# A change to a kernel

A Trainium2 kernel in raw Bass for eight cores. Each change is traced through the code before it is run; then its result is given, and at the end why.

## The inputs

From the reference program:

~~~python
D_MODEL = 2048
BATCH = 2
SEQ = 8192
DEPTH = 1
D_CONV = D_MODEL // 2
CONV_K = 31
D_SGU = D_MODEL // 2
SGU_GROUPS = 8
SGU_HEAD = D_SGU // SGU_GROUPS
CHUNK = 128
D_FF = 5632
FFN_K = 3
N_MOD = 6
D_IN = 2 * D_CONV + 2 * D_SGU + 2 * D_MODEL
EPS = 1e-6
def setup_inputs(seed: int = 0) -> dict:
    key = jax.random.key(seed)
    ks = jax.random.split(key, 24)
    L, D = DEPTH, D_MODEL
    n = lambda k, shape, s: jax.random.normal(k, shape, jnp.float32) * s
    return {
        "x": n(ks[0], (BATCH, SEQ, D), 1.0),
        "c": n(ks[1], (BATCH, D), 1.0),
        "w_ada": n(ks[2], (L, D, N_MOD * D), 0.5 * D ** -0.5),
        "b_ada": n(ks[3], (L, N_MOD * D), 0.01),
        "norm1_g": 1.0 + n(ks[4], (L, D), 0.02),
        "w_in": n(ks[5], (L, D, D_IN), D ** -0.5),
        "b_in": n(ks[6], (L, D_IN), 0.01),
        "conv_dw_w": n(ks[7], (L, CONV_K, D_CONV), CONV_K ** -0.5),
        "conv_dw_b": n(ks[8], (L, D_CONV), 0.01),
        "conv_ln_g": 1.0 + n(ks[9], (L, D_CONV), 0.02),
        "conv_ln_b": n(ks[10], (L, D_CONV), 0.01),
        "w_conv_out": n(ks[11], (L, D_CONV, D), D_CONV ** -0.5),
        "sgu_ln_g": 1.0 + n(ks[12], (L, D_SGU), 0.02),
        "sgu_ln_b": n(ks[13], (L, D_SGU), 0.01),
        "w_spatial": n(ks[14], (L, SGU_GROUPS, CHUNK, CHUNK), CHUNK ** -0.5),
        "b_spatial": 1.0 + n(ks[15], (L, SGU_GROUPS, CHUNK), 0.01),
        "w_sgu_out": n(ks[16], (L, D_SGU, D), D_SGU ** -0.5),
        "w_out": n(ks[17], (L, D, D), D ** -0.5),
        "norm2_g": 1.0 + n(ks[18], (L, D), 0.02),
        "w_up": n(ks[19], (L, D, 2 * D_FF), D ** -0.5),
        "ffn_dw_w": n(ks[20], (L, FFN_K, 2 * D_FF), FFN_K ** -0.5),
        "ffn_dw_b": n(ks[21], (L, 2 * D_FF), 0.01),
        "w_down": n(ks[22], (L, D_FF, D), D_FF ** -0.5),
        "final_g": 1.0 + n(ks[23], (D,), 0.02),
    }
~~~

## The kernel

This version passes the check below. Parts that the changes do not touch are left out, as marked.

~~~python
import numpy as np
from contextlib import ExitStack
import concourse.bass as bass
import concourse.mybir as mybir
from concourse.bass_utils import run_bass_kernel_spmd
F32 = mybir.dt.float32
BF16 = mybir.dt.bfloat16
AF = mybir.ActivationFunctionType
ALU = mybir.AluOpType
D = 2048
KC = 16
DC = 1024
CC = 8
CONV_K = 31
HALO = CONV_K - 1
EPS = 1e-6
NCORES = 8
SLOT_E = 4096
# ... lines 19 to 25 stand in the diff
    o = 0
# ... lines 27 to 30 left out
class Stretch:
    def __init__(self, h0, width, skip, glu0, own, ulens):
        self.h0, self.W = h0, width
        self.m0, self.M = skip, width - skip
        self.glu0, self.A = glu0, width - glu0
# ... lines 36 to 54 stand in the diff
        self.TM = 768
        self.nslot = 6
        self.ntmp = 5
        self.ndt = 3
# ... lines 59 to 66 left out
        self.at = {}
    def put(self, key, freed):
        b = self.i
        self.at[key] = (b, self.freed[b])
        self.freed[b] = freed
        self.i = (b + 1) % self.n
class Tally:
    def __init__(self, nc, st, known):
        self.nc, self.st, self.known = nc, st, known
# ... lines 76 to 80 left out
    def did(self, name, *key, by=1):
        self.n[name] = self.n.get(name, 0) + by
        self.seen[(name,) + key] = self.n[name]
        return self.sem(name), by
    def ev(self, name, *key):
        if self.known and (name,) + key not in self.known:
            raise KeyError((name,) + key)
        return self.sem(name), self.known.get((name,) + key, 1)
# ... lines 89 to 93 left out
    lo = hh * cfg.HK
# ... lines 95 to 105 left out
def plan_buffers(cfg):
    bank, tmp, dt, xb = Ring(8), Ring(cfg.ntmp), Ring(cfg.ndt), Ring(cfg.nxs)
# ... lines 108 to 115 left out
    def stats(t, which):
        for s in range(2):
            bank.put(("ms", t, which, s), ("std", t, which, s))
# ... lines 119 to 125 left out
    for t in range(n_st):
# ... lines 127 to 134 left out
        for vh in range(2):
            for n in range(cfg.st[t].chunks):
# ... lines 137 to 144 stand in the diff
                bank.put(("umm", t, g, s), ("ug", t, g, s))
                tmp.put(("gu", t, g, s), ("ub", t, g, s))
            for s in range(2):
# ... lines 148 to 156 stand in the diff
                bank.put(("gb", t, j, s), ("sb", t, j, s))
                bank.put(("ga", t, j, s), ("sa", t, j, s))
# ... lines 159 to 196 left out
def _build(cfg, known):
    FC, HK, TM, NTOK, NOUT = cfg.FC, cfg.HK, cfg.TM, cfg.NTOK, cfg.NOUT
    ST = cfg.st
    NST = len(ST)
    nc = bass.Bass("TRN2", target_bir_lowering=False, dynamic_dma_scratch_size=8192)
    voff, NV = vec_layout(cfg)
    BANK, TMP, DT, XS = plan_buffers(cfg)
    def din(name, shape):
        return nc.dram_tensor(name, list(shape), F32, kind="ExternalInput").ap()
    xd = din("xT", [128, KC, NTOK])
    vecs_d = din("vecs", [128, NV])
    bvbc_d = din("bvbc", [128, 1024])
# ... lines 209 to 215 stand in the diff
    w_so_d = din("w_so", [8, 128, SLOT_E // 2])
    w_out_d = din("w_out", [8, 128, SLOT_E])
# ... lines 218 to 221 left out
    with ExitStack() as st:
        def sb(name, shape, dt):
            return st.enter_context(nc.sbuf_tensor(name, list(shape), dt))
        T_ = Tally(nc, st, known)
# ... lines 226 to 242 stand in the diff
        wsp = G[:, 0:1024]
        bsp = G[:, 1024:2048]
# ... lines 245 to 267 stand in the diff
        banks = [st.enter_context(nc.psum_tensor(f"bank{i}", [128, 512], F32)) for i in range(8)]
        def V(name, j):
            o, _ = voff[name]
            return vecs[:, o + j:o + j + 1]
# ... lines 272 to 275 left out
        def bk(*key):
            return banks[BANK[key][0]]
        def tm(*key):
            return tmps[TMP[key][0]]
# ... lines 280 to 282 left out
            return ev(f"xs{XS[key][0]}", *key)
# ... lines 284 to 290 stand in the diff
        def _(pool):
            order = []
            held = [None] * cfg.nslot
            def load(pieces, until):
# ... lines 295 to 297 left out
                for at, src, n in pieces:
                    pool.dma_start(out=slots[s][:, at:at + n], in_=src).then_inc(
# ... lines 300 to 302 left out
            def ada(t, blocks):
                if t == 0:
# ... lines 305 to 311 stand in the diff
                    if j % 2 == 0:
                        load([(0, w_in_d[4 + j // 2], full)], ("gat", t, j + 1, 1))
# ... lines 314 to 341 left out
        def _(sp):
# ... lines 343 to 347 left out
            sp.dma_start(out=vecs[:], in_=vecs_d).then_inc(*did("c_vecs", by=16))
            for q in range(4):
                sp.dma_start(out=x[:, 4 * q:4 * q + 4, :], in_=xd[:, 4 * q:4 * q + 4, 0:TM]).then_inc(
                    *did(f"xin{q}", by=16))
            sp.dma_start(out=maskT, in_=mask_d).then_inc(*did("c_mask", by=16))
            sp.dma_start(out=wsp, in_=wsp_d).then_inc(*did("c_wsp", by=16))
            sp.dma_start(out=bsp, in_=bsp_d).then_inc(*did("c_bsp", by=16))
# ... lines 355 to 360 stand in the diff
                    sp.wait_ge(*ev("bfull_out"))
                    sp.dma_start(out=bvbc, in_=bvbc_d).then_inc(*did("bvbc", t, by=16))
                    sp.dma_start(out=bfull, in_=bfull_d).then_inc(*did("bfin", t, by=16))
                    p = ST[t - 1]
                    for q in range(4):
                        sp.wait_ge(*ev("fin", t - 1, 4 * q + 3))
# ... lines 367 to 372 stand in the diff
                if t + 1 < NST:
                    n_ = ST[t + 1]
# ... lines 375 to 385 left out
        def _(pe):
# ... lines 387 to 393 left out
            def bank(*key):
                b, freed = BANK[key]
                if freed:
                    pe.wait_ge(*ev(*freed))
                return banks[b]
            def mm(psap, pairs):
                n = len(pairs)
                for i, (l, r) in enumerate(pairs):
                    ins = pe.matmul(psap, lhsT=l, rhs=r, start=(i == 0), stop=(i == n - 1))
                return ins
# ... lines 404 to 412 left out
            def stats(t, which, src, cols, squared, halves=(0, 1)):
                for s in halves:
                    c0, n = cols[s]
                    b_ = bank("ms", t, which, s)
                    pe.wait_ge(*ev(*squared))
                    mm(b_[:, :n], [(onesD[:], src[:, k, c0:c0 + n]) for k in range(KC)]).then_inc(
                        *did("ms", t, which, s))
            pe.wait_ge(*ev("ones1"))
            for half in range(2):
                b_ = bank("wsum", half)
                pe.wait_ge(*ev("wsb", half * 4 + 3))
                for gg in range(4):
                    g = half * 4 + gg
                    ins = mm(b_[:, gg * 128:(gg + 1) * 128], [(ones1[:], wsb[:, g, :])])
# ... lines 427 to 433 stand in the diff
                for j in range(CC):
# ... lines 435 to 450 left out
                for vh in range(2):
                    wv = [wv256(slot()), wv256(slot())]
                    for n in range(s_.chunks):
                        b_ = bank("vmm", t, vh, n)
                        for bb in range(2):
                            ins = mm(b_[:, bb * 256:(bb + 1) * 256],
# ... lines 457 to 474 stand in the diff
                        wu = wv256(slot())
                    c = slice((g % 2) * 128, (g % 2 + 1) * 128)
                    for s, (c0, n) in enumerate(s_.uls):
                        lo = s_.m0 + c0
                        mm(bank("umm", t, g, s)[:, :n], [(wu[:, k, c], h[:, k, lo:lo + n]) for k in range(KC)]
                           ).then_inc(*did("umm", t, g, s))
                    for s, (c0, n) in enumerate(s_.uls):
                        b_ = bank("smm", t, g, s)
                        if g == 0 and s == 0:
                            pe.wait_ge(*ev("vn", t, s_.chunks - 1))
# ... lines 485 to 509 stand in the diff
                        wgb, wga = wv256(slot()), wv256(slot())
                        wcs = slot()[:, :].rearrange("p (h k c) -> p h k c", h=2, c=256)
                    c = slice((j % 2) * 128, (j % 2 + 1) * 128)
                    for s, (c0, n) in enumerate(s_.mix):
# ... lines 514 to 521 left out
                        mm(b_[:, :n], [(wcs[:, 1, k, c], ub[:, k, c0:c0 + n]) for k in range(CC)]).then_inc(
# ... lines 523 to 530 stand in the diff
                wo = {}
                for i, (j, s) in enumerate(order):
# ... lines 533 to 539 stand in the diff
                    for k in range(KC):
# ... lines 541 to 544 left out
                    ins.then_inc(*did("omm", t, j, s))
                for hh in range(2):
                    if hh == 1 and t + 1 < NST:
                        stats(t + 1, 0, S, ST[t + 1].nrm, ("sq", t + 1, 0, KC - 1, 1))
                    wu = {}
# ... lines 550 to 556 stand in the diff
                        for half, name in ((1, "upg"), (0, "upv")):
                            b_ = bank(name, t, jf, s)
# ... lines 559 to 584 left out
        def _(act):
# ... lines 586 to 590 left out
            def std(t, which, s, c0, n):
                act.wait_ge(*ev("ms", t, which, s))
                act.activation(out=rstd[:, c0:c0 + n], in_=bk("ms", t, which, s)[:, :n], func=AF.Sqrt,
                               bias=epsT[:], scale=1.0).then_inc(*did("std", t, which, s))
            def apply(t, which, k, s, shift, lo, n):
                act.wait_ge(*ev("nt", t, which, k, s))
                act.activation(out=h[:, k, lo:lo + n], in_=dts[DT["nt", t, which, k, s][0]][:, :n],
                               func=AF.Identity, bias=MOD(shift + k), scale=1.0).then_inc(
                    *did("h", t, which, k, s))
# ... lines 600 to 613 left out
            for t, s_ in enumerate(ST):
# ... lines 615 to 627 left out
                nT = s_.chunks
# ... lines 629 to 644 stand in the diff
                        act.wait_ge(*ev("umm", t, g, s))
# ... lines 646 to 665 stand in the diff
                        act.wait_ge(*ev("gb", t, j, s))
                        act.activation(out=sb_[:, :n], in_=bk("gb", t, j, s)[:, :n], func=AF.Sigmoid,
                                       bias=V("b_gb", j), scale=1.0).then_inc(*did("sb", t, j, s))
                        sa = tmp("sa", t, j, s)
                        act.wait_ge(*ev("ga", t, j, s))
                        act.activation(out=sa[:, :n], in_=bk("ga", t, j, s)[:, :n], func=AF.Sigmoid,
                                       bias=V("b_ga", j), scale=1.0).then_inc(*did("sa", t, j, s))
# ... lines 673 to 679 stand in the diff
                    act.wait_ge(*ev("x1", t, j, s))
# ... lines 681 to 687 stand in the diff
                        for half, name, o in ((1, "upg", "og"), (0, "upv", "ov")):
                            o_ = tmp(o, t, jf, s)
                            jj = half * FC + jf
                            act.wait_ge(*ev(name, t, jf, s))
                            act.activation(out=o_[:, :n], in_=bk(name, t, jf, s)[:, 2:n + 2], func=AF.Identity,
                                           bias=V("fdb", jj), scale=fd(jj, 2)).then_inc(*did(o + "0", t, jf, s))
# ... lines 694 to 722 left out
        def _(dve):
# ... lines 724 to 732 left out
            def scaled(t, which, k, s, src, g0, c0, n):
                d = dtmp("nt", t, which, k, s)
                dve.scalar_tensor_tensor(out=d[:, :n], in0=src, scalar=MOD(g0 + k),
                                         in1=rstd[:, c0:c0 + n], op0=ALU.mult, op1=ALU.mult).then_inc(
                    *did("nt", t, which, k, s))
            def ada(t, blocks):
                if t == 0:
                    for b in blocks:
                        dve.wait_ge(*ev("ada", b))
                        dve.tensor_tensor(out=dv[:, 2 * b:2 * b + 2], in0=bk("ada", b)[:, 0:2],
# ... lines 743 to 754 stand in the diff
                                         in1=rstd[:, 0:p.own], op0=ALU.mult, op1=ALU.mult).then_inc(
                    *did("fin", t, k))
# ... lines 757 to 763 stand in the diff
                dve.tensor_tensor(out=wsb[:, g, :], in0=wsp[:, g * 128:(g + 1) * 128], in1=maskT,
                                  op=ALU.mult).then_inc(*did("wsb", g))
# ... lines 766 to 790 left out
            for t, s_ in enumerate(ST):
                nT = s_.chunks
# ... lines 793 to 808 stand in the diff
                                    final(t - 1, n_fin)
# ... lines 810 to 812 left out
                            recip(t - 1, 2, s, c0, n)
# ... lines 814 to 820 stand in the diff
                    dve.wait_ge(*ev("yout", t - 1))
                for vh in range(2):
                    for n in range(nT):
                        dve.wait_ge(*ev("vmm", t, vh, n))
                        c = slice(vh * 512, (vh + 1) * 512)
                        dve.tensor_tensor(out=vall[:, n, c], in0=bk("vmm", t, vh, n)[:, :], in1=bvbc[:, c],
# ... lines 827 to 833 stand in the diff
                            dve.bn_stats(out=bnst[:, n - 1, 0:6], in_=vall[:, n - 1, 0:512])
# ... lines 835 to 837 left out
                dve.wait_ge(*ev("vg", t, nT - 1))
                dve.bn_stats(out=bnst[:, nT - 1, 0:6], in_=vall[:, nT - 1, 0:512])
                dve.bn_stats(out=bnst[:, nT - 1, 6:12], in_=vall[:, nT - 1, 512:1024]).then_inc(
                    *did("bns", t, nT - 1))
                dve.wait_ge(*ev("bns", t, nT - 1))
# ... lines 843 to 845 left out
                dve.reciprocal(out=bnmv[:, 0:nT, 2], in_=bnmv[:, 0:nT, 2]).then_inc(*did("vrstd", t))
                dve.wait_ge(*ev("vrstd", t))
                for n in range(nT):
# ... lines 849 to 863 stand in the diff
                        d = dtmp("t2", t, g, s)
                        b_ = bk("smm", t, g, s)
                        dve.wait_ge(*ev("smm", t, g, s))
# ... lines 867 to 875 stand in the diff
                            in0=b_[:, at:n].rearrange("p (q c) -> p q c", c=128), scalar=V("slg", g),
                            in1=bf.unsqueeze(1).broadcast_to([128, q, 128]), op0=ALU.mult, op1=ALU.add).then_inc(
                            *did("t2", t, g, s))
                        dve.wait_ge(*ev("t2", t, g, s))
                        dve.wait_ge(*ev("ug", t, g, s))
# ... lines 881 to 909 stand in the diff
                        sa, sb_ = tm("sa", t, j, s), tm("sb", t, j, s)
                        dve.wait_ge(*ev("sb", t, j, s))
                        dve.wait_ge(*ev("yb", t, j, s))
                        dve.tensor_tensor(out=sb_[:, :n], in0=sb_[:, :n], in1=bk("yb", t, j, s)[:, :n],
# ... lines 914 to 921 stand in the diff
                    ada(t, ADA_MRG.get(j, ()))
                if t == 0:
                    dve.wait_ge(*ev("mod", 39))
                    o, _ = voff["n2g"]
                    dve.scalar_tensor_tensor(out=dv[:, 112:128], in0=dv[:, 64:80], scalar=1.0,
                                             in1=vecs[:, o:o + KC], op0=ALU.add, op1=ALU.mult).then_inc(*did("g2p"))
                    dve.wait_ge(*ev("g2p"))
                order = out_order(cfg)
                for i, (j, s) in enumerate(order):
# ... lines 931 to 933 left out
# ... lines 934 to 940 stand in the diff
# ... lines 941 to 946 left out
                    dve.tensor_scalar(out=h[:, :, 0:2], in0=h[:, :, 0:2], scalar1=V("flag", 0), scalar2=None,
                                      op0=ALU.mult).then_inc(*did("hlead", t))
# ... lines 949 to 1001 left out
def _fm(v, n):
    return np.asarray(v, np.float32).reshape(n, 128).T
def prep_shared(cfg, inp):
    FC, HK, DFF = cfg.FC, cfg.HK, cfg.DFF
    f = lambda a: np.asarray(a, np.float32)
    sh = {}
# ... lines 1008 to 1019 left out
    sh["bvbc"] = np.ascontiguousarray(np.broadcast_to(b_in[3072:4096][None, :], (128, 1024)))
# ... lines 1021 to 1027 stand in the diff
        o, n = voff[name]
        assert arr.shape == (128, n), (name, arr.shape, n)
        vecs[:, o:o + n] = arr
# ... lines 1031 to 1034 left out
    put("b_agate", _fm(b_in[1024:2048], CC))
# ... lines 1036 to 1045 stand in the diff
    put("fdb", _fm(f(inp["ffn_dw_b"])[0], 2 * FC))
# ... lines 1047 to 1049 left out
def make_in_maps(cfg, inp):
    x = np.asarray(inp["x"], np.float32)
    c = np.asarray(inp["c"], np.float32)
    B, S, _ = x.shape
# ... lines 1054 to 1056 left out
    sh, voff = prep_shared(cfg, inp)
    in_maps = []
    for core in range(NCORES):
# ... lines 1060 to 1066 left out
        vecs = sh["vecs"].copy()
# ... lines 1068 to 1076 left out
def kernel(**inp):
    cfg = CFG
    x = np.asarray(inp["x"], np.float32)
    B, S, _ = x.shape
# ... lines 1081 to 1088 left out
    for core in range(NCORES):
# ... lines 1090 to 1093 left out
~~~

## The check

Each version is built for the chip and then run in the instruction-level simulator with its race detector on. The run must end, and the outputs must be finite and agree with the reference within bounds. A version can fail by a data race, a semaphore race, a deadlock, NaN or inf, wrong values, a read of memory that it has not written, or a refusal by the build. The simulator fills memory that was never written with NaN and refuses most reads of bytes that still belong to an earlier tile.

## Change 1, to the kernel above

~~~diff
--- before.py
+++ after.py
@@ -19,7 +19,7 @@
 def vec_layout(cfg):
     FC = cfg.FC
     items = [("n1g", KC), ("n2g", KC), ("fg", KC), ("b_aval", CC), ("b_agate", CC), ("b_u", CC),
-             ("b_ga", KC), ("b_gb", KC), ("cdw", CC * CONV_K), ("cdb", CC), ("clg", CC), ("clb", CC),
+             ("b_ga", KC), ("b_gb", KC), ("cdw4", CC * (CONV_K + 3) * 4), ("cdb4", 4 * CC), ("clg4", 4 * CC), ("clb4", 4 * CC),
              ("slg", CC), ("slb", CC), ("fdw", 2 * FC * 3), ("fdb", 2 * FC), ("bada", 96),
              ("flag", 1), ("cT", KC)]
     off = {}
@@ -36,19 +36,23 @@
         self.own, self.lead = own, self.M - own
         self.chunks = width // 128
         self.half = own // 2
-        self.glus = ((0, self.A // 2), (self.A // 2, self.A // 2))
+        g = -(-self.A // 8) * 4
+        self.glus = ((0, g), (g, self.A - g))
         self.mix = ((0, self.half + self.lead), (self.half + self.lead, self.half))
+        pre = self.lead - 2 if self.lead else 0
+        self.n2 = ((pre, self.mix[0][1] - pre), self.mix[1])
+        self.Q = self.M // 4
         self.nrm = ((0, width // 2), (width // 2, width // 2))
         self.uls = ((0, ulens[0]), (ulens[0], ulens[1]))
         self.fin = ((0, self.half), (self.half, self.half))
         self.h2 = 2 - self.lead
-        self.a0 = 30 - (skip - glu0)
+        self.q0 = 8 - (skip - glu0) // 4
 class Cfg:
     def __init__(self):
         self.DFF = 5632
         self.FC = self.DFF // 128
         self.HK = self.FC // 2
-        self.st = (Stretch(0, 768, 126, 96, 640, (386, 256)), Stretch(768, 768, 0, 0, 768, (384, 384)),
+        self.st = (Stretch(0, 768, 124, 92, 640, (388, 256)), Stretch(768, 768, 0, 0, 768, (384, 384)),
                    Stretch(1536, 640, 0, 0, 640, (384, 256)))
         self.NTOK = 2176
         self.NOUT = 2048
@@ -137,8 +141,9 @@
                 bank.put(("vmm", t, vh, n), ("vadd", t, vh, n))
             ada(t, ADA_V[vh])
         for j in range(CC):
-            for s in range(2):
-                bank.put(("cmm", t, j, s), ("ac", t, j, s))
+            if j % 2 == 0:
+                for r in range(4):
+                    bank.put(("cmm", t, j // 2, r), ("ac", t, j + 1, r))
             ada(t, ADA_CONV[j])
         for g in range(CC):
             for s in range(2):
@@ -148,9 +153,8 @@
                 bank.put(("smm", t, g, s), ("t2", t, g, s))
                 dt.put(("t2", t, g, s), ("ub", t, g, s))
             if g == 0:
-                for s in range(2):
-                    bank.put(("lnm", t, s), ("mean", t, s))
-                    bank.put(("lnq", t, s), ("var", t, s))
+                bank.put(("lnm", t), ("mean", t))
+                bank.put(("lnq", t), ("var", t))
             ada(t, ADA_U.get(g, ()))
         for j in range(KC):
             for s in range(2):
@@ -209,7 +213,8 @@
     bsp_d = din("bsp", [128, 1024])
     wsp_d = din("wspT", [128, 1024])
     mask_d = din("maskT", [128, 128])
-    ident_d = din("ident", [128, 128])
+    eye4_d = din("eye4", [128, 32])
+    onesp_d = din("ones_p", [128, 128])
     w_ada_d = din("w_ada", [48, 128, SLOT_E])
     w_in_d = din("w_in", [32, 128, SLOT_E])
     w_co_d = din("w_co", [8, 128, SLOT_E // 2])
@@ -226,17 +231,20 @@
         did, ev = T_.did, T_.ev
         X = sb("X", [128, KC * TM], F32)
         x = X[:, :].rearrange("p (k t) -> p k t", t=TM)
-        acb = X[:, 0:CC * TM].rearrange("p (c t) -> p c t", t=TM)
+        TQ = TM // 4
+        NG = 4 * CC
+        acb = X[:, 0:CC * TM].rearrange("p (g q) -> p g q", q=TQ)
         vall = X[:, 0:6 * 1024].rearrange("p (n c) -> p n c", c=1024)
         XB = X[:, CC * TM:].bitcast(BF16)
-        a2 = XB[:, 0:CC * TM].rearrange("p (c t) -> p c t", t=TM)
+        a2 = XB[:, 0:CC * TM].rearrange("p (c f q) -> p c f q", f=4, q=TQ)
         ub = XB[:, CC * TM:2 * CC * TM].rearrange("p (c t) -> p c t", t=TM)
-        dgs = [XB[:, i * CONV_K * 128:(i + 1) * CONV_K * 128].rearrange("p (k c) -> p k c", c=128) for i in range(3)]
+        NM = CONV_K + 3
+        DGE = NM * 128
         G = sb("G", [128, HK * TM // 2], F32)
         gbuf = G[:, :].bitcast(BF16).rearrange("p (c t) -> p c t", t=TM)
-        AW = HALO + TM
-        AWW = CC * AW // 2
-        abuf = G[:, 0:AWW].bitcast(BF16).rearrange("p (c t) -> p c t", t=AW)
+        AQ = 8 + TQ
+        AWW = CC * AQ * 2
+        abuf = G[:, 0:AWW].bitcast(BF16).rearrange("p (c f q) -> p c f q", f=4, q=AQ)
         vn = G[:, AWW:AWW + 3072].bitcast(BF16).rearrange("p (n c) -> p n c", c=1024)
         bvbc = G[:, AWW + 3072:AWW + 4096]
         bfull = G[:, AWW + 4096:AWW + 5120]
@@ -245,23 +253,31 @@
         maskT = G[:, 2048:2176]
         sq2 = G[:, HK * TM // 2 - KC * TM // 2:].bitcast(BF16).rearrange("p (k t) -> p k t", t=TM)
         h = sb("h", [128, KC, TM + 2], BF16)
-        S = sb("S", [128, KC, TM], BF16)
+        S_ = sb("S", [128, KC * TM], BF16)
+        S = S_[:, :].rearrange("p (k t) -> p k t", t=TM)
+        ac16 = S_[:, 0:CC * TM].rearrange("p (g q) -> p g q", q=TQ)
+        acsq = S_[:, CC * TM:].rearrange("p (g q) -> p g q", q=TQ)
+        a2p = ac16
+        DG_AT = (0, 1, 2, 0, 1, 0, 1, 0)
+        DG_BEFORE = (None, None, None, 0, 1, 3, 4, 5)
+        dgs = [d.rearrange("p (m f c) -> p m f c", f=4, c=32)
+               for d in (XB[:, 0:DGE], XB[:, DGE:2 * DGE], S_[:, KC * TM - DGE:])]
         slots = [sb(f"slot{i}", [128, SLOT_E], BF16) for i in range(cfg.nslot)]
-        tmps = [sb(f"tmp{i}", [128, 386], F32) for i in range(cfg.ntmp)]
-        dts = [sb(f"dt{i}", [128, 386], F32) for i in range(cfg.ndt)]
+        tmps = [sb(f"tmp{i}", [128, 388], F32) for i in range(cfg.ntmp)]
+        dts = [sb(f"dt{i}", [128, 388], F32) for i in range(cfg.ndt)]
         xs = [sb(f"xs{i}", [128, 386], F32) for i in range(cfg.nxs)]
         rstd = sb("rstd", [128, TM], F32)
-        mean = sb("mean", [128, TM], F32)
+        mean = sb("mean", [128, TQ], F32)
         vecs = sb("vecs_s", [128, NV], F32)
         dv = sb("dv", [128, 96 + 2 * KC], F32)
         wsb = sb("wsb", [128, CC, 128], BF16)
         onesD = sb("onesD", [128, 128], BF16)
-        onesC = sb("onesC", [128, 128], BF16)
+        onesP = sb("onesP", [128, 4, 32], BF16)
         ones1 = sb("ones1", [128, 128], BF16)
-        identb = sb("identb", [128, 128], BF16)
+        eye4 = sb("eye4_s", [128, 32], BF16)
         csb = sb("csb", [128, KC], BF16)
         hcar = sb("hcar", [128, KC, 2], BF16)
-        acar = sb("acar", [128, CC, HALO], BF16)
+        acar = sb("acar", [128, CC, 4, 8], BF16)
         bnst = sb("bnst", [128, 6, 12], F32)
         bnmv = sb("bnmv", [128, 6, 4], F32)
         epsT = sb("epsT", [128, 1], F32)
@@ -284,7 +300,7 @@
         def wv256(sl):
             return sl[:, :].rearrange("p (k c) -> p k c", c=256)
         o_bada = voff["bada"][0]
-        o_cdw = voff["cdw"][0]
+        o_cdw = voff["cdw4"][0]
         up0, up1 = up_order(cfg, 0), up_order(cfg, 1)
         block = st.enter_context(nc.Block())
         @block.gpsimd
@@ -305,7 +321,8 @@
                     for b in blocks:
                         load([(0, w_ada_d[b], SLOT_E)], ("ada", b))
             full, half = SLOT_E, SLOT_E // 2
-            pool.dma_start(out=identb[:], in_=ident_d).then_inc(*did("c_ident", by=16))
+            pool.dma_start(out=eye4[:], in_=eye4_d).then_inc(*did("c_eye", by=16))
+            pool.dma_start(out=onesP[:, :, :].rearrange("p f c -> p (f c)"), in_=onesp_d).then_inc(*did("onesP", by=16))
             ada(0, ADA_N1)
             for t in range(NST):
                 for j in range(CC):
@@ -355,6 +372,14 @@
             sp.dma_start(out=bvbc, in_=bvbc_d).then_inc(*did("bvbc", 0, by=16))
             sp.wait_ge(*ev("bfull", 1))
             sp.dma_start(out=bfull_d, in_=bfull).then_inc(*did("bfull_out", by=16))
+            def channels(t):
+                Q = ST[t].Q
+                for j in range(CC):
+                    for r in range(4):
+                        sp.wait_ge(*ev("a2p", t, 4 * j + r))
+                        for f in range(4):
+                            sp.dma_start(out=a2[32 * r:32 * r + 32, j, f, 0:Q],
+                                         in_=a2p[32 * f:32 * f + 32, 4 * j + r, 0:Q]).then_inc(*did("a2", t, by=16))
             for t, s_ in enumerate(ST):
                 if t > 0:
                     sp.wait_ge(*ev("dmm", t - 1, 1, KC - 1, 1))
@@ -367,6 +392,7 @@
                         sp.dma_start(out=yd[:, 4 * q:4 * q + 4, p.h0 + p.W - p.own - 128:p.h0 + p.W - 128],
                                      in_=x[:, 4 * q:4 * q + 4, p.lead:p.lead + p.own]).then_inc(
                             *did("yout", t - 1, by=16))
+                channels(t)
                 for j, s in out_order(cfg):
                     c0, n = s_.mix[s]
                     xload(("res", t, j, s), j, s_.h0 + s_.m0 + c0, n)
@@ -427,7 +453,6 @@
                 ins.then_inc(*did("wsum", half))
             pe.wait_ge(*ev("csb"))
             ada(0, ADA_N1[:8])
-            pe.wait_ge(*ev("onesC"))
             stats(0, 0, S, ST[0].nrm, ("sq", 0, 0, KC - 1))
             ada(0, ADA_N1[8:])
             for t, s_ in enumerate(ST):
@@ -457,18 +482,26 @@
                                      [(h[:, k, n * 128:(n + 1) * 128], wv[bb][:, k, :]) for k in range(KC)])
                         ins.then_inc(*did("vmm", t, vh, n))
                     ada(t, ADA_V[vh])
+                Q = s_.Q
                 for j in range(CC):
-                    for s, (c0, n) in enumerate(s_.mix):
-                        b_ = bank("cmm", t, j, s)
-                        if s == 0:
-                            pe.wait_ge(*ev("dg", t, j))
-                            if j == 0 and s_.lead:
-                                pe.wait_ge(*ev("aready", t))
-                            elif j == 0:
-                                pe.wait_ge(*ev("ahalo", t))
-                                pe.wait_ge(*ev("glu", t, CC - 1, 1))
-                        mm(b_[:, :n], [(dgs[j % 3][:, k, :], abuf[:, j, c0 + k:c0 + k + n]) for k in range(CONV_K)]
-                           ).then_inc(*did("cmm", t, j, s))
+                    if j % 2 == 0:
+                        cb = [bank("cmm", t, j // 2, r) for r in range(4)]
+                    pe.wait_ge(*ev("dg", t, j))
+                    if j == 0 and s_.lead:
+                        pe.wait_ge(*ev("aready", t))
+                    elif j == 0:
+                        pe.wait_ge(*ev("ahalo", t))
+                        pe.wait_ge(*ev("glu", t, CC - 1, 1))
+                    at = (j % 2) * TQ
+                    for m in range(NM):
+                        for r in range(4):
+                            rows = slice(32 * r, 32 * r + 32)
+                            q = (m + 2) // 4
+                            ins = pe.matmul(cb[r][:, at:at + Q],
+                                            lhsT=dgs[DG_AT[j]][rows, m, :, :].rearrange("p f c -> p (f c)"),
+                                            rhs=abuf[rows, j, (m + 2) % 4, q:q + Q], start=(m == 0),
+                                            stop=(m == NM - 1))
+                    ins.then_inc(*did("cmm", t, j))
                     ada(t, ADA_CONV[j])
                 for g in range(CC):
                     if g % 2 == 0:
@@ -485,25 +518,22 @@
                         at = 0
                         first = 0 if s_.lead else -1
                         if s == 0 and s_.lead:
-                            mm(b_[:, 0:2], [(vn[:, 0, g * 128:(g + 1) * 128], wsb[:, g, 126:128])])
-                            at = 2
+                            mm(b_[:, 0:4], [(vn[:, 0, g * 128:(g + 1) * 128], wsb[:, g, 124:128])])
+                            at = 4
                         for i in range((n - at) // 128):
                             ch = first + 1 + (3 * s) + i
                             ins = mm(b_[:, at:at + 128], [(vn[:, ch, g * 128:(g + 1) * 128], wsb[:, g, :])])
                             at += 128
                         ins.then_inc(*did("smm", t, g, s))
                     if g == 0:
-                        for s, (c0, n) in enumerate(s_.mix):
-                            b_ = bank("lnm", t, s)
-                            if s == 0:
-                                pe.wait_ge(*ev("acc", t, CC - 1))
-                            mm(b_[:, :n], [(onesC[:], S[:, j, c0:c0 + n]) for j in range(CC)]).then_inc(
-                                *did("lnm", t, s))
-                            b_ = bank("lnq", t, s)
-                            if s == 0:
-                                pe.wait_ge(*ev("acq", t, CC - 1))
-                            mm(b_[:, :n], [(onesC[:], S[:, CC + j, c0:c0 + n]) for j in range(CC)]).then_inc(
-                                *did("lnq", t, s))
+                        lnw = onesP[:, :, :].rearrange("p f c -> p (f c)")
+                        b_ = bank("lnm", t)
+                        pe.wait_ge(*ev("onesP"))
+                        pe.wait_ge(*ev("acc", t, CC - 1))
+                        mm(b_[:, :Q], [(lnw, ac16[:, i, 0:Q]) for i in range(NG)]).then_inc(*did("lnm", t))
+                        b_ = bank("lnq", t)
+                        pe.wait_ge(*ev("acq", t, CC - 1))
+                        mm(b_[:, :Q], [(lnw, acsq[:, i, 0:Q]) for i in range(NG)]).then_inc(*did("lnq", t))
                     ada(t, ADA_U.get(g, ()))
                 for j in range(KC):
                     if j % 2 == 0:
@@ -523,8 +553,8 @@
                             *did("yb", t, j, s))
                         b_ = bank("ya", t, j, s)
                         if j == 0 and s == 0:
-                            pe.wait_ge(*ev("a2", t, CC - 1))
-                        mm(b_[:, :n], [(wcs[:, 0, k, c], a2[:, k, c0:c0 + n]) for k in range(CC)]).then_inc(
+                            pe.wait_ge(*ev("a2", t))
+                        mm(b_[:, :n], [(wcs[:, 0, k, c], a2[:, k, :, c0 // 4:(c0 + n) // 4]) for k in range(CC)]).then_inc(
                             *did("ya", t, j, s))
                     ada(t, ADA_MRG.get(j, ()))
                 order = out_order(cfg)
@@ -533,7 +563,7 @@
                     if j // 2 not in wo:
                         wo[j // 2] = wv256(slot())
                     if i == len(order) - 5:
-                        stats(t, 1, sq2, s_.mix, ("sq", t, 1, KC - 1, 0), (0,))
+                        stats(t, 1, sq2, s_.n2, ("sq", t, 1, KC - 1, 0), (0,))
                     c = slice((j % 2) * 128, (j % 2 + 1) * 128)
                     c0, n = s_.mix[s]
                     b_ = bank("omm", t, j, s)
@@ -550,7 +580,7 @@
                     seen = set()
                     for i, (jf, s) in enumerate(up_order(cfg, hh)):
                         if hh == 0 and i == 1:
-                            stats(t, 1, sq2, s_.mix, ("sq", t, 1, KC - 1, 1), (1,))
+                            stats(t, 1, sq2, s_.n2, ("sq", t, 1, KC - 1, 1), (1,))
                         if jf not in wu:
                             wu[jf] = wv256(slot())
                         lo, n = s * s_.half, s_.half + 2
@@ -629,16 +659,19 @@
                 act.wait_ge(*ev("bna", t, nT - 1))
                 act.activation(out=bnmv[:, 0:nT, 2], in_=bnmv[:, 0:nT, 1], func=AF.Sqrt, bias=epsT[:],
                                scale=1.0).then_inc(*did("vstd", t))
+                Q = s_.Q
                 for j in range(CC):
-                    for s, (c0, n) in enumerate(s_.mix):
-                        act.wait_ge(*ev("cmm", t, j, s))
-                        if j == 0 and s == 0:
-                            act.wait_ge(*ev("vn", t, nT - 1))
-                        act.activation(out=acb[:, j, c0:c0 + n], in_=bk("cmm", t, j, s)[:, :n], func=AF.Identity,
-                                       bias=V("cdb", j), scale=1.0).then_inc(*did("ac", t, j, s))
-                    act.wait_ge(*ev("ac", t, j, 1))
-                    act.activation(out=S[:, CC + j, 0:s_.M], in_=acb[:, j, 0:s_.M], func=AF.Square).then_inc(
-                        *did("acq", t, j))
+                    act.wait_ge(*ev("cmm", t, j))
+                    if j == 0:
+                        act.wait_ge(*ev("vn", t, nT - 1))
+                    at = (j % 2) * TQ
+                    for r in range(4):
+                        act.activation(out=acb[:, 4 * j + r, 0:Q], in_=bk("cmm", t, j // 2, r)[:, at:at + Q],
+                                       func=AF.Identity, bias=V("cdb4", 4 * j + r), scale=1.0).then_inc(
+                            *did("ac", t, j, r))
+                    act.wait_ge(*ev("ac", t, j, 3))
+                    act.activation(out=acsq[:, 4 * j:4 * j + 4, 0:Q], in_=acb[:, 4 * j:4 * j + 4, 0:Q],
+                                   func=AF.Square).then_inc(*did("acq", t, j))
                 for g in range(CC):
                     for s, (c0, n) in enumerate(s_.uls):
                         gu = tmp("gu", t, g, s)
@@ -646,20 +679,17 @@
                         act.activation(out=gu[:, :n], in_=bk("umm", t, g, s)[:, :n], func=AF.Gelu,
                                        bias=V("b_u", g), scale=1.0).then_inc(*did("ug", t, g, s))
                     if g == 1:
-                        if t > 0:
-                            act.wait_ge(*ev("fin", t - 1, KC - 1))
-                        for s, (c0, n) in enumerate(s_.mix):
-                            act.wait_ge(*ev("lnm", t, s))
-                            act.activation(out=mean[:, c0:c0 + n], in_=bk("lnm", t, s)[:, :n],
-                                           func=AF.Identity).then_inc(*did("mean", t, s))
-                        for s, (c0, n) in enumerate(s_.mix):
-                            act.wait_ge(*ev("var", t, s))
-                            act.activation(out=rstd[:, c0:c0 + n], in_=rstd[:, c0:c0 + n], func=AF.Sqrt,
-                                           bias=epsT[:], scale=1.0).then_inc(*did("lstd", t, s))
+                        act.wait_ge(*ev("lnm", t))
+                        act.activation(out=mean[:, 0:Q], in_=bk("lnm", t)[:, :Q], func=AF.Identity).then_inc(
+                            *did("mean", t))
+                        act.wait_ge(*ev("var", t))
+                        act.activation(out=rstd[:, 0:Q], in_=rstd[:, 0:Q], func=AF.Sqrt, bias=epsT[:],
+                                       scale=1.0).then_inc(*did("lstd", t))
                 for j in range(CC):
                     act.wait_ge(*ev("lt", t, j))
-                    act.activation(out=a2[:, j, 0:s_.M], in_=acb[:, j, 0:s_.M], func=AF.Silu, bias=V("clb", j),
-                                   scale=V("clg", j)).then_inc(*did("a2", t, j))
+                    for i in range(4 * j, 4 * j + 4):
+                        act.activation(out=a2p[:, i, 0:Q], in_=acb[:, i, 0:Q], func=AF.Silu, bias=V("clb4", i),
+                                       scale=V("clg4", i)).then_inc(*did("a2p", t, i))
                 for j in range(KC):
                     for s, (c0, n) in enumerate(s_.mix):
                         sb_ = tmp("sb", t, j, s)
@@ -673,7 +703,7 @@
                 order = out_order(cfg)
                 for i, (j, s) in enumerate(order):
                     if i == len(order) - 5:
-                        std(t, 1, 0, *s_.mix[0])
+                        std(t, 1, 0, *s_.n2[0])
                         if t == 0:
                             act.wait_ge(*ev("mod", 31))
                     c0, n = s_.mix[s]
@@ -681,7 +711,7 @@
                     act.activation(out=sq2[:, j, c0:c0 + n], in_=x[:, j, c0:c0 + n], func=AF.Square).then_inc(
                         *did("sq", t, 1, j, s))
                     for k in NRM2_A.get(i - len(order), ()):
-                        apply(t, 1, k, 0, 48, s_.h2, s_.mix[0][1])
+                        apply(t, 1, k, 0, 48, s_.h2 + s_.n2[0][0], s_.n2[0][1])
                 for hh in range(2):
                     for i, (jf, s) in enumerate(up_order(cfg, hh)):
                         n = s_.half
@@ -743,12 +773,13 @@
                                           in1=vecs[:, o_bada + 2 * b:o_bada + 2 * b + 2], op=ALU.add).then_inc(
                             *did("mod", b))
             def conv_build(t, j):
-                wj = vecs[:, o_cdw + j * CONV_K:o_cdw + (j + 1) * CONV_K]
-                if j >= 3:
-                    dve.wait_ge(*ev("cmm", t, j - 3, 1))
+                wj = vecs[:, o_cdw + j * NM * 4:o_cdw + (j + 1) * NM * 4]
+                if DG_BEFORE[j] is not None:
+                    dve.wait_ge(*ev("cmm", t, DG_BEFORE[j]))
                 dve.tensor_tensor(
-                    out=dgs[j % 3][:, :, :], in0=identb[:, :].unsqueeze(1).broadcast_to([128, CONV_K, 128]),
-                    in1=wj.unsqueeze(2).broadcast_to([128, CONV_K, 128]), op=ALU.mult).then_inc(*did("dg", t, j))
+                    out=dgs[DG_AT[j]].rearrange("p m f c -> p (m f) c"),
+                    in0=eye4[:, :].unsqueeze(1).broadcast_to([128, NM * 4, 32]),
+                    in1=wj.unsqueeze(2).broadcast_to([128, NM * 4, 32]), op=ALU.mult).then_inc(*did("dg", t, j))
             def final(t, k):
                 p = ST[t]
                 dve.scalar_tensor_tensor(out=x[:, k, p.lead:p.M], in0=x[:, k, p.lead:p.M], scalar=V("fg", k),
@@ -757,7 +788,6 @@
             dve.memset(epsT[:], EPS).then_inc(*did("epsT"))
             dve.memset(onesD[:], 1.0 / D).then_inc(*did("onesD"))
             dve.memset(ones1[:], 1.0).then_inc(*did("ones1"))
-            dve.memset(onesC[:], 1.0 / DC).then_inc(*did("onesC"))
             dve.wait_ge(*ev("c_mask"))
             dve.wait_ge(*ev("c_wsp"))
             for g in range(CC):
@@ -793,16 +823,19 @@
                 if t > 0:
                     dve.wait_ge(*ev("dmm", t - 1, 1, KC - 1, 1))
                     dve.wait_ge(*ev("acar", t - 1))
-                    dve.tensor_copy(out=abuf[:, :, 0:HALO], in_=acar[:]).then_inc(*did("ahalo", t))
+                    dve.tensor_copy(out=abuf[:, :, :, 0:8].rearrange("p c f q -> p (c f) q"),
+                                    in_=acar[:, :, :, :].rearrange("p c f q -> p (c f) q")).then_inc(*did("ahalo", t))
                 n_fin = 0
                 for j in range(CC):
                     for s, (c0, n) in enumerate(s_.glus):
                         dve.wait_ge(*ev("sig", t, j, s))
                         dve.wait_ge(*ev("val", t, j, s))
-                        lo = s_.a0 + c0
-                        dve.scalar_tensor_tensor(out=abuf[:, j, lo:lo + n], in0=bk("val", t, j, s)[:, :n],
-                                                 scalar=V("b_aval", j), in1=tm("sg", t, j, s)[:, :n], op0=ALU.add,
-                                                 op1=ALU.mult).then_inc(*did("glu", t, j, s))
+                        lo = s_.q0 + c0 // 4
+                        dve.scalar_tensor_tensor(
+                            out=abuf[:, j, :, lo:lo + n // 4],
+                            in0=bk("val", t, j, s)[:, :n].rearrange("p (q f) -> p f q", f=4), scalar=V("b_aval", j),
+                            in1=tm("sg", t, j, s)[:, :n].rearrange("p (q f) -> p f q", f=4), op0=ALU.add,
+                            op1=ALU.mult).then_inc(*did("glu", t, j, s))
                         if t > 0 and j > 0:
                             for _ in range(2):
                                 if n_fin < KC:
@@ -814,7 +847,8 @@
                     ada(t, ADA_GLU.get(j, ()))
                 if s_.lead:
                     dve.wait_ge(*ev("glu", t, CC - 1, 1))
-                    dve.tensor_scalar(out=abuf[:, :, 0:32], in0=abuf[:, :, 0:32], scalar1=V("flag", 0), scalar2=None,
+                    pre = abuf[:, :, :, 0:9].rearrange("p c f q -> p (c f) q")
+                    dve.tensor_scalar(out=pre, in0=pre, scalar1=V("flag", 0), scalar2=None,
                                       op0=ALU.mult).then_inc(*did("aready", t))
                 dve.wait_ge(*ev("bvbc", t))
                 if t > 0:
@@ -827,7 +861,7 @@
                                           op=ALU.add).then_inc(*did("vadd", t, vh, n))
                         if vh == 0 and n < 3:
                             if n == 0 and t == 0:
-                                dve.wait_ge(*ev("c_ident"))
+                                dve.wait_ge(*ev("c_eye"))
                             conv_build(t, n)
                         if vh == 1 and n > 0:
                             dve.wait_ge(*ev("vg", t, n - 1))
@@ -849,15 +883,18 @@
                     dve.tensor_scalar(out=vn[:, n, :], in0=vall[:, n, :], scalar1=bnmv[:, n, 0:1],
                                       scalar2=bnmv[:, n, 2:3], op0=ALU.subtract, op1=ALU.mult
                                       ).then_inc(*did("vn", t, n))
+                Q = s_.Q
                 for j in range(CC):
                     if j + 3 < CC:
                         conv_build(t, j + 3)
-                    dve.wait_ge(*ev("ac", t, j, 1))
-                    dve.tensor_copy(out=S[:, j, 0:s_.M], in_=acb[:, j, 0:s_.M]).then_inc(*did("acc", t, j))
+                    dve.wait_ge(*ev("ac", t, j, 3))
+                    dve.tensor_copy(out=ac16[:, 4 * j:4 * j + 4, 0:Q], in_=acb[:, 4 * j:4 * j + 4, 0:Q]).then_inc(
+                        *did("acc", t, j))
                     ada(t, ADA_CONV[j])
                 if t + 1 < NST:
-                    e = s_.a0 + s_.A
-                    dve.tensor_copy(out=acar[:], in_=abuf[:, :, e - HALO:e]).then_inc(*did("acar", t))
+                    dve.tensor_copy(out=acar[:, :, :, :].rearrange("p c f q -> p (c f) q"),
+                                    in_=abuf[:, :, :, Q:Q + 8].rearrange("p c f q -> p (c f) q")).then_inc(
+                        *did("acar", t))
                 dve.wait_ge(*ev("bfin", t) if t > 0 else ev("bfull_out"))
                 for g in range(CC):
                     for s, (c0, n) in enumerate(s_.uls):
@@ -867,9 +904,9 @@
                         at = 0
                         bf = bfull[:, g * 128:(g + 1) * 128]
                         if s == 0 and s_.lead:
-                            dve.scalar_tensor_tensor(out=d[:, 0:2], in0=b_[:, 0:2], scalar=V("slg", g),
-                                                     in1=bf[:, 126:128], op0=ALU.mult, op1=ALU.add)
-                            at = 2
+                            dve.scalar_tensor_tensor(out=d[:, 0:4], in0=b_[:, 0:4], scalar=V("slg", g),
+                                                     in1=bf[:, 124:128], op0=ALU.mult, op1=ALU.add)
+                            at = 4
                         q = (n - at) // 128
                         dve.scalar_tensor_tensor(
                             out=d[:, at:n].rearrange("p (q c) -> p q c", c=128),
@@ -881,29 +918,27 @@
                         dve.tensor_tensor(out=ub[:, g, c0:c0 + n], in0=d[:, :n], in1=tm("gu", t, g, s)[:, :n],
                                           op=ALU.mult).then_inc(*did("ub", t, g, s))
                     if g == 1:
-                        for s, (c0, n) in enumerate(s_.mix):
-                            r = rstd[:, c0:c0 + n]
-                            dve.wait_ge(*ev("mean", t, s))
-                            dve.tensor_tensor(out=r, in0=mean[:, c0:c0 + n], in1=mean[:, c0:c0 + n],
-                                              op=ALU.mult).then_inc(*did("msq", t, s))
-                            dve.wait_ge(*ev("msq", t, s))
-                            dve.wait_ge(*ev("lnq", t, s))
-                            dve.tensor_tensor(out=r, in0=bk("lnq", t, s)[:, :n], in1=r, op=ALU.subtract).then_inc(
-                                *did("var", t, s))
+                        r = rstd[:, 0:Q]
+                        dve.wait_ge(*ev("mean", t))
+                        dve.tensor_tensor(out=r, in0=mean[:, 0:Q], in1=mean[:, 0:Q], op=ALU.mult).then_inc(
+                            *did("msq", t))
+                        dve.wait_ge(*ev("msq", t))
+                        dve.wait_ge(*ev("lnq", t))
+                        dve.tensor_tensor(out=r, in0=bk("lnq", t)[:, :Q], in1=r, op=ALU.subtract).then_inc(
+                            *did("var", t))
                     if g == 2:
-                        for s, (c0, n) in enumerate(s_.mix):
-                            r = rstd[:, c0:c0 + n]
-                            dve.wait_ge(*ev("lstd", t, s))
-                            dve.reciprocal(out=r, in_=r).then_inc(*did("lrstd", t, s))
-                        dve.wait_ge(*ev("lrstd", t, 1))
-                    if g >= 3:
-                        for j in {3: (0, 1), 4: (2, 3), 5: (4, 5), 6: (6,), 7: (7,)}[g]:
-                            a = acb[:, j, 0:s_.M]
-                            dve.tensor_tensor(out=a, in0=a, in1=mean[:, 0:s_.M], op=ALU.subtract).then_inc(
-                                *did("ls", t, j))
+                        r = rstd[:, 0:Q]
+                        dve.wait_ge(*ev("lstd", t))
+                        dve.reciprocal(out=r, in_=r).then_inc(*did("lrstd", t))
+                        dve.wait_ge(*ev("lrstd", t))
+                    if g >= 2:
+                        for j in {2: (0,), 3: (1, 2), 4: (3, 4), 5: (5, 6), 6: (7,), 7: ()}[g]:
+                            a = acb[:, 4 * j:4 * j + 4, 0:Q]
+                            dve.tensor_tensor(out=a, in0=a, in1=mean[:, 0:Q].unsqueeze(1).broadcast_to([128, 4, Q]),
+                                              op=ALU.subtract).then_inc(*did("ls", t, j))
                             dve.wait_ge(*ev("ls", t, j))
-                            dve.tensor_tensor(out=a, in0=a, in1=rstd[:, 0:s_.M], op=ALU.mult).then_inc(
-                                *did("lt", t, j))
+                            dve.tensor_tensor(out=a, in0=a, in1=rstd[:, 0:Q].unsqueeze(1).broadcast_to([128, 4, Q]),
+                                              op=ALU.mult).then_inc(*did("lt", t, j))
                     ada(t, ADA_U.get(g, ()))
                 for j in range(KC):
                     for s, (c0, n) in enumerate(s_.mix):
@@ -914,8 +949,9 @@
                                           op=ALU.mult).then_inc(*did("myb", t, j, s))
                         dve.wait_ge(*ev("sa", t, j, s))
                         dve.wait_ge(*ev("ya", t, j, s))
-                        dve.tensor_tensor(out=sa[:, :n], in0=sa[:, :n], in1=bk("ya", t, j, s)[:, :n],
-                                          op=ALU.mult).then_inc(*did("mya", t, j, s))
+                        by4 = sa[:, :n].rearrange("p (q f) -> p q f", f=4)
+                        dve.tensor_tensor(out=by4, in0=by4, in1=bk("ya", t, j, s)[:, :n].rearrange(
+                            "p (f q) -> p q f", f=4), op=ALU.mult).then_inc(*did("mya", t, j, s))
                         dve.wait_ge(*ev("mya", t, j, s))
                         dve.tensor_tensor(out=S[:, j, c0:c0 + n], in0=sa[:, :n], in1=sb_[:, :n],
                                           op=ALU.add).then_inc(*did("mrg", t, j, s))
@@ -934,7 +970,7 @@
                     dve.scalar_tensor_tensor(out=x[:, j, c0:c0 + n], in0=bk("omm", t, j, s)[:, :n],
                                              scalar=MOD(32 + j), in1=xb("res", t, j, s)[:, 0:n], op0=ALU.mult,
                                              op1=ALU.add).then_inc(*did("x1", t, j, s))
-                    c1, n1 = s_.mix[0]
+                    c1, n1 = s_.n2[0]
                     if i == len(order) - 5:
                         recip(t, 1, 0, c1, n1)
                         if not s_.lead:
@@ -1021,7 +1057,8 @@
     sh["bsp"] = np.ascontiguousarray(np.broadcast_to(f(inp["b_spatial"])[0].reshape(1, 1024), (128, 1024)))
     sh["wspT"] = np.ascontiguousarray(f(inp["w_spatial"])[0].transpose(2, 0, 1).reshape(128, 1024))
     sh["maskT"] = np.ascontiguousarray(np.triu(np.ones((128, 128), np.float32)))
-    sh["ident"] = np.ascontiguousarray(np.eye(128, dtype=np.float32))
+    sh["eye4"] = np.ascontiguousarray(np.tile(np.eye(32, dtype=np.float32), (4, 1)))
+    sh["ones_p"] = np.ascontiguousarray(np.kron(np.eye(4, dtype=np.float32), np.full((32, 32), 1.0 / DC, np.float32)))
     voff, NV = vec_layout(cfg)
     vecs = np.zeros((128, NV), np.float32)
     def put(name, arr):
@@ -1036,10 +1073,15 @@
     put("b_u", _fm(b_in[2048:3072], CC))
     put("b_ga", _fm(b_in[4096:6144], KC))
     put("b_gb", _fm(b_in[6144:8192], KC))
-    put("cdw", np.ascontiguousarray(f(inp["conv_dw_w"])[0].reshape(CONV_K, CC, 128).transpose(2, 1, 0)).reshape(128, CC * CONV_K))
-    put("cdb", _fm(f(inp["conv_dw_b"])[0], CC))
-    put("clg", _fm(f(inp["conv_ln_g"])[0], CC))
-    put("clb", _fm(f(inp["conv_ln_b"])[0], CC))
+    w = f(inp["conv_dw_w"])[0]
+    w4 = np.zeros((CONV_K + 3, 4, DC), np.float32)
+    for t in range(4):
+        w4[t:t + CONV_K, t] = w
+    put("cdw4", np.ascontiguousarray(w4.reshape((CONV_K + 3) * 4, CC, 128).transpose(2, 1, 0)).reshape(128, -1))
+    by32 = lambda v: np.tile(f(v)[0].reshape(4 * CC, 32).T, (4, 1))
+    put("cdb4", by32(inp["conv_dw_b"]))
+    put("clg4", by32(inp["conv_ln_g"]))
+    put("clb4", by32(inp["conv_ln_b"]))
     put("slg", _fm(f(inp["sgu_ln_g"])[0], CC))
     put("slb", _fm(f(inp["sgu_ln_b"])[0], CC))
     put("fdw", np.ascontiguousarray(f(inp["ffn_dw_w"])[0].reshape(3, 2 * FC, 128).transpose(2, 1, 0)).reshape(128, 2 * FC * 3))
~~~

### Trace

1. The diff, hunk by hunk.
   - `vec_layout`: `cdw4` (1088 columns), `cdb4`, `clg4`, `clb4` (32 each).
   - `Stretch`: new `glus`, `n2`, `Q`, `q0`. Stretch 0 now has skip 124, glu0 92 and lead 4.
   - `plan_buffers`: four `cmm` banks per pair of `j`, freed by `("ac", t, j + 1, r)`. One `lnm` and one `lnq` bank.
   - Inputs: `eye4`, `ones_p`.
   - SBUF views: `acb`, `a2`, `abuf`, `ac16`, `acsq`, `a2p`, three `dgs`.
   - Pool: two casting loads. SP: `channels(t)`, 128 DMAs on `a2`.
   - PE: the conv in four row groups, `lnm`/`lnq`, `ya` from the phase layout, 4-column `smm` lead.
   - ACT: `ac`, `acq`, `mean`, `lstd`, `a2p`. DVE: `conv_build`, GLU layout, halo, layer norm, merge.
   - Host: the new arrays.

2. Stretch 0 numbers. M = 644, A = 676, Q = 161, `g` = 85·4 = 340, so `glus` = (0,340), (340,336). `q0` = 8 − 32/4 = 0. GLU writes quads 0–84 and 85–168. The conv reads `q:q + Q` with q = (m+2)//4, at most 8, so up to quad 169 exclusive. All are written. Stretch 1 has Q = 192, `q0` = 8 and halo quads 0–7 from `acar`. `abuf[:, :, :, Q:Q + 8]` is the last 32 positions in both cases. Zeroing quads 0–8 covers 36 positions, 92 to 127. The indices close.

3. Is the filter right? Output position 4q+f, tap k, reads logical index 4q+f+k+2. With m = f+k this is column `(m + 2) % 4`, quad `(m + 2) // 4`. `w4[t:t + CONV_K, t] = w` places tap k at m = k+t. The host array becomes [128, 8, 136], indexed m·4+f, which agrees with `wj` and `p m f c -> p (m f) c`. Output partition 32f+c is channel 128j+32r+c, matching `cdb4` column 4j+r. This closes.

4. SBUF regions. DGE = 34·128 = 4352. `dgs[0]` and `dgs[1]` take `XB` 0–8703; `dgs[2]` takes `S_` 7936–12287. `acsq` for j = 2 covers 7680–8447 and overlaps `dgs[2]`, but ACT writes it after `act.wait_ge(*ev("cmm", t, j))` with j = 2, the only user of `dgs[2]`. Blocks 0 and 1 end at 7680. `ub` (6144 up) overlaps `dgs[1]`, but its first write follows `smm`, issued after the last `cmm` on PE. `DG_BEFORE` names the previous user of each buffer: 3→0, 4→1, 5→3, 6→4, 7→5. This closes.

5. `a2p` reuses `ac16`. ACT has waited for `lnm`, which read it, and `a2` waits for each `a2p`. The `a2` semaphore gets 128·16 = 2048 per stretch; PE waits only for the full total. `mrg` overwrites `S` only after `ya`, which follows that wait. Each DMA moves `32f` rows into `32r` rows with matching indices. This closes.

6. SBUF space. Growth: `vecs` 912·4 = 3648, `mean` −2304, `eye4` −192, `acar` +32, temporaries +64; net +1248 bytes.
   - X 49152, G 33792, h 24640, S 24576, slots 49152 give 181312.
   - Temporaries 12416, `rstd` and `mean` 3840, `vecs` 7076, `dv` 512, `wsb` 2048, the remainder 1828 give 209032.
   - With 224 KiB less the 8192 scratch, 221184, there are 12152 bytes for `xs` at 1544 each. Seven fit; `nxs` is in a left-out line, so this does not close completely.

7. Operands of the new matmuls. `lhsT` and `rhs` start at partitions 0, 32, 64, 96 with K = 32, positions that the Trainium skill's TensorE page allows. The four row groups write four different banks, which meets the PSUM page's warning on row tiles. `ya` pairs a flat output of 324 with a [4, 81] operand; counts agree, and the merge reads `p (f q) -> p q f`. Whether the builder compares ranks is not printed.

8. Who uses the conv banks, and when? For j = 0 PE takes `cb` and writes `cb[r][:, 0:161]`, with `ins.then_inc(*did("cmm", t, j))`. ACT waits for it and reads `bk("cmm", t, j // 2, r)[:, at:at + Q]`. For j = 1 the line `if j % 2 == 0:` skips `bank(...)`, so PE takes no free wait, and writes `cb[r][:, 192:353]` of the same four banks. Does any other wait hold PE until ACT has read j = 0?
   - `pe.wait_ge(*ev("dg", t, j))` with j = 1 is met by a build made at `conv_build(t, n)`, n = 1, during the first `vmm` half. DVE does it well before `ac`.
   - The `aready` and `ahalo` waits apply to j = 0 only.
   - `ada(t, ADA_CONV[j])` may take other banks at t = 0; its list is left out. For t > 0, the pool's and DVE's `ada` act under `if t == 0`; PE's own body is left out.

   So nothing printed orders `ac(t, 0, r)` before the j = 1 matmuls.

9. Is this only possible or certain? ACT's j = 0 reads also wait for `vn(t, nT - 1)`, which delays them, while PE continues with 136 matmuls for j = 1. The same holds for j = 2, 3: `dg` 3 waits for `cmm` 0 on DVE, and does not name `ac(t, 2, r)`. For j = 7, `dg` 7 is built at DVE's j = 4, after `cmm` 5, again before `ac(t, 6, r)`. The columns are disjoint, so no byte is read half-written. The zero-region clear of j = 1's `start` keeps j = 0's data too. But the Trainium skill's PSUM page states that a TensorE write and a ScalarE read on one bank and quadrant at once collide even at disjoint columns, and that guarding is by bank. All 128 partitions are touched by both.

10. Did the earlier code share a bank so? `wsum` and `vmm` fill several column ranges, but increment once after the last, and the reader comes after. The old `cmm` had one bank per (j, s). The new pairing is therefore the first with a reader between two writers of one bank.

11. Remaining places. The removed `fin` wait on ACT: DVE runs `final` itself and waits `yout` before writing `rstd`, so nothing is lost. `mean`, `var`, `lstd`, `lrstd` chain across engines with a wait each. `ls` writes `acb` after `mean`, which follows `acq` on ACT. `n2` for stretch 0 is (2,322), so `apply` starts at h column −2+2 = 0 and ends at 322. `uls` (388,256) fits the 388-wide temporaries; `smm` uses 4 + 3·128. For deadlock: DVE's build of j = 5 needs `cmm` 3, whose `dg` 3 is built at DVE's j = 0, and whose banks are already held. This closes unless an `ADA_CONV` entry holds more than four blocks.

12. Weighing: the arithmetic, regions and DMA exchange close. The one finding is the pair of `j` sharing banks, with ACT reading `cb[r]` for even `j` while PE writes it for odd `j`, unordered in every stretch. It is met at the first conv pair. The remaining doubt is whether the check works by bank or by bytes. The forecast is a PSUM bank conflict.

Verdict before the run: it fails with a data race (chance of passing: 36 in 100).

### Result

The version failed with a data race.

~~~text
PsumBankConflict: PSUM bank conflict (core 0): Activation READ(bank6) and the earlier PE WRITE(bank6) both use PSUM bank 6, partitions 0-31, and nothing orders them: the earlier instruction is PE instruction #1941 and engine Activation is only synchronized with PE instructions through #1776.
Prior Instruction I-3929 :  PE Matmult out=[dt.float32@bank6_set+192:[[512, 128], [1, 161]]] in=[dt.bfloat16@G_set+1408:[[16896, 32], [1, 161]], dt.bfloat16@X_set+20864:[[24576, 32], [1, 128]]] start_tensor_calc=False stop_tensor_calc=True tile_size=(32, 128) tile_position=(0, 0) 
Current Instruction I-31930 : ACT Activation out=[dt.float32@X_set:[[12288, 128], [1, 161]]] in=[dt.float32@bank6_set:[[512, 128], [1, 161]], dt.float32@vecs_s_set+1192:[[1769, 128], [1, 1]], 1, 0] func=ActivationFunctionType.Identity  update:S[ac]++1
~~~

## Trying a fix

Step 8 found this fault. PE #1941 is the last j = 1 tap (m = 33, r = 0) at bank6 column 192; Activation's read at column 0 is `ac(0, 0, 0)`, ordered only through #1776. Each odd j needs PE to wait for the fourth `ac` of j - 1.

~~~diff
--- before.py
+++ after.py
@@ -488,4 +488,6 @@
                         cb = [bank("cmm", t, j // 2, r) for r in range(4)]
                     pe.wait_ge(*ev("dg", t, j))
+                    if j % 2 == 1:
+                        pe.wait_ge(*ev("ac", t, j - 1, 3))
                     if j == 0 and s_.lead:
                         pe.wait_ge(*ev("aready", t))
~~~

The `ac` count for r = 3 includes the reads of r = 0, 1 and 2, so all four banks are free of readers when an odd j starts, in all four pairs of every stretch. The new wait closes no circle: `ac` of an even j needs only its own `cmm`, `vn` and earlier ACT work. DVE's wait for `cmm` 3 stays reachable. The remaining risk is a later fault, in the layer norm, exchange or left-out `n2` users, that this one hid. Chance of passing: 77 in 100.

The patched version passed the check.

The run confirms that one wait per odd `j`, in all four pairs, clears the conflict and that no later fault or deadlock shows; the patched version was not run on a chip. The patch cures the fault and keeps the paired banks. It gives up the overlap of PE's odd-`j` matmuls with Activation's reads of the even `j`; for `j` = 1 that also puts PE behind `vn`.

## Why change 1 failed

The rule goes by bank and quadrant, not by column. The Trainium skill's PSUM page states it for the chip: a TensorE write and a ScalarE read on one bank and quadrant at once collide even at disjoint columns, and the read mostly returns wrong data. A chip would be harmed whenever the two overlap in time. Before the change each (`j`, `s`) had its own `cmm` bank, and `bank(...)` made the next user wait for its `ac`.

The trace in hindsight. The forecast before the first run was right. Step 8 decided it, and step 9 supplied the bank rule that makes disjoint columns no defence. Both hold against the reported pair, `j` = 0 against `j` = 1.

The sums of step 6 stand on recount: the five `tmps` and three `dts` of 388 floats give 12416, 3072 + 768 gives 3840, and the remainder, `onesD`, `onesP`, `ones1`, `eye4`, `csb`, `hcar`, `acar`, `bnst`, `bnmv` and `epsT`, comes to 256·3 + 64 + 32 + 64 + 512 + 288 + 96 + 4 = 1828.

Step 6 rested on the left-out `nxs`, step 8 partly on left-out `ada` code. The failing build reaching simulation settles the space doubt and step 7's operand-rank doubt. The pass of the patched version bears out step 11's reading that the remaining places close, as far as the check reaches.

To carry over. When a change lets two matmul groups share a PSUM bank in the same quadrant at different columns, with a reader between the two, check that the second group's writes wait for that reader of the first group, since the collision rule goes by bank and quadrant rather than by column.
